# A change to a kernel

A Trainium2 kernel in raw Bass. Each change is traced through the code before it is run; then its result is given, and at the end why.

## The inputs

From the reference program:

~~~python
D_MODEL = 1024
BATCH = 1
SEQ = 2048
DEPTH = 1
CTX_LEN = 256
GRID_W = 64
RMS_EPS = 1e-6
ROPE_BASE = 10000.0
GDN_HEADS = 4
GDN_DK = 128
GDN_DV = 128
GDN_QK_W = GDN_HEADS * GDN_DK
GDN_V_W = GDN_HEADS * GDN_DV
CONV_W = 5
CHUNK = 64
N_DIR = 2
FNET_GROUPS = 4
FNET_GROUP_CH = 64
FNET_W = FNET_GROUPS * FNET_GROUP_CH
NA_HEADS = 4
NA_DH = 64
NA_W = NA_HEADS * NA_DH
WIN_R = 8
WIN_C = 16
N_BRANCH = 3
N_EXPERTS = 16
EC_CAPACITY_FACTOR = 2
D_EXPERT = 1024
IN_SPLITS = (GDN_QK_W, GDN_QK_W, GDN_V_W, GDN_V_W, N_DIR * GDN_HEADS, N_DIR * GDN_HEADS,
             FNET_W, NA_W, NA_W, NA_W, N_BRANCH * D_MODEL)
N_IN = sum(IN_SPLITS)
kernel_name = 'hybrid_gdn_fnet_natten_ec_moe_dit'
_drawn_inputs = setup_inputs
def setup_inputs(seed: int = 0) -> dict:
    key = jax.random.key(seed)
    ks = jax.random.split(key, 26)
    f32 = jnp.float32
    L, D = DEPTH, D_MODEL
    nrm = lambda k, shape, s: jax.random.normal(k, shape, f32) * s
    dt = jnp.exp(jax.random.uniform(ks[11], (L, N_DIR, GDN_HEADS), f32, math.log(1e-3), math.log(1e-1)))
    return {
        'x': nrm(ks[0], (BATCH, SEQ, D), 1.0),
        'c': nrm(ks[1], (BATCH, D), 1.0),
        'ctx': nrm(ks[2], (BATCH, CTX_LEN, D), 1.0),
        'c_ctx': nrm(ks[3], (D,), 1.0),
        'w_mod': nrm(ks[4], (L, D, 6 * D), 0.5 * D ** -0.5),
        'b_mod': nrm(ks[5], (L, 6 * D), 0.01),
        'norm1_w': 1.0 + nrm(ks[6], (L, D), 0.1),
        'norm2_w': 1.0 + nrm(ks[7], (L, D), 0.1),
        'w_in': nrm(ks[8], (L, D, N_IN), D ** -0.5),
        'conv_w': nrm(ks[9], (L, CONV_W, 2 * GDN_QK_W + GDN_V_W), CONV_W ** -0.5),
        'a_log': jnp.log(jax.random.uniform(ks[10], (L, N_DIR, GDN_HEADS), f32, 1.0, 16.0)),
        'dt_bias': dt + jnp.log(-jnp.expm1(-dt)),
        'gdn_norm_w': 1.0 + nrm(ks[12], (L, GDN_DV), 0.1),
        'na_qn_w': 1.0 + nrm(ks[13], (L, NA_DH), 0.1),
        'na_kn_w': 1.0 + nrm(ks[14], (L, NA_DH), 0.1),
        'na_rpb': nrm(ks[15], (L, NA_HEADS, 2 * WIN_R - 1, 2 * WIN_C - 1), 0.1),
        'w_br_a': nrm(ks[16], (L, GDN_V_W, D), GDN_V_W ** -0.5),
        'w_br_b': nrm(ks[17], (L, FNET_W, D), FNET_W ** -0.5),
        'w_br_c': nrm(ks[18], (L, NA_W, D), NA_W ** -0.5),
        'w_out': nrm(ks[19], (L, D, D), D ** -0.5),
        'w_router': nrm(ks[20], (L, D, N_EXPERTS), D ** -0.5),
        'w_e_gate': nrm(ks[21], (L, N_EXPERTS, D, D_EXPERT), D ** -0.5),
        'w_e_up': nrm(ks[22], (L, N_EXPERTS, D, D_EXPERT), D ** -0.5),
        'w_e_down': nrm(ks[23], (L, N_EXPERTS, D_EXPERT, D), D_EXPERT ** -0.5),
    }
def setup_inputs(seed=0):
    import zlib
    import numpy as np
    out = dict(_drawn_inputs(seed))
    spreads = {}
    factors = {'ctx': 4.319,
     'b_mod': 6.684,
     'norm2_w': 3.073,
     'a_log': 4.632,
     'gdn_norm_w': 5.456,
     'na_qn_w': 8.0,
     'na_kn_w': 8.0,
     'na_rpb': 8.0}
    for name, (base, spread) in spreads.items():
        noise = np.random.default_rng([zlib.crc32(name.encode()), seed]).standard_normal(out[name].shape)
        drawn = base * np.exp(spread * noise) if base else spread * noise
        out[name] = __import__('jax').numpy.asarray(drawn.astype(out[name].dtype))
    for name, factor in factors.items():
        out[name] = (out[name] * factor).astype(out[name].dtype)
    return out
~~~

## The kernel

This version passes the check below. Parts that the changes do not touch are left out, as marked.

~~~python
from collections import namedtuple
from contextlib import ExitStack
import numpy as np
import concourse.bass as bass
from concourse import mybir
F32 = mybir.dt.float32
U32 = mybir.dt.uint32
F32R = mybir.dt.float32r
ACT = mybir.ActivationFunctionType
ALU = mybir.AluOpType
AX_X = mybir.AxisListType.X
P = 128
D = 1024
KD = D // P
CTX = 256
SEQ = 2048
T = CTX + SEQ
NT = T // P
CT = CTX // P
LT = SEQ // P
POS = NT + CT
EPS = 1e-6
H = 4
# ... lines 24 to 27 left out
CONVO = CONVW - 2 * PAD
GRID = 64
WR, WC = 8, 16
ROWS = SEQ // GRID
DH = 64
HP = 2
# ... lines 34 to 37 left out
BLOCKS = [(0, CTX)] + [(CTX + 512 * b, 512) for b in range(4)]
NEG = -1e30
C_ID, C_ONE, C_BLK, C_ROT = 0, P, 2 * P, 3 * P
C_DIR = 4 * P
# ... lines 42 to 45 left out
C_FLIP = C_WIN + GRID
C_W = C_FLIP + P
# ... lines 48 to 51 left out
F_W = F_K2 + 2 * P
class Steps:
    def __init__(self, eng, sem, start=0):
        self.eng, self.sem, self.start, self.n = eng, sem, start, 0
    def done(self, ins):
        self.n += 1
        return ins.then_inc(self.sem, 1)
    def settle(self):
        self.eng.wait_ge(self.sem, self.start + self.n)
def hold(eng, sem):
    eng.sem_inc(sem, 1)
def sbuf(nc, c, name, shape, dt=F32):
    return c.enter_context(nc.sbuf_tensor("sb_" + name, shape, dt))
def psum(nc, c, name, shape=(P, 512), dt=F32):
    return c.enter_context(nc.psum_tensor(name, list(shape), dt))
def sems(nc, c, prefix, names):
    made = {n: nc.alloc_semaphore(prefix + "_" + n) for n in names.split()}
    def clear():
        nc.clear_and_free_semaphores(list(made.values()))
# ... lines 71 to 215 stand in the diff
NG = len(TG)
NROT = NB - 1
# ... lines 218 to 221 left out
def windows(eng, window):
    for kind in range(3):
        window((0, kind), (0, kind - 1) if kind > 0 else None, (0, kind - 2) if kind > 1 else None)
    with eng.Fori(1, H) as h:
        for kind in range(3):
# ... lines 227 to 233 stand in the diff
        cv = sbuf(nc, c, "cv", [P, CONVO])
        sl = sbuf(nc, c, "sl", [P, 3, T])
        tt = sbuf(nc, c, "turned", [P, NT, P])
        rs = sbuf(nc, c, "rsb", [P, T])
# ... lines 238 to 256 stand in the diff
                def stores(h):
                    for kind in range(2):
                        sp.wait_ge(s.rot, NROT * (2 * h + kind + 1))
                        store(h, dst[kind], sl[:, kind].rearrange("p (n c) -> p n c", c=P), s_st[kind])
                    for kind in range(2):
                        sp.wait_ge(s.trc, NG * (2 * h + kind + 1))
# ... lines 263 to 287 stand in the diff
                    last.then_inc(s.proj, 1)
                def turn_pairs(h, kind, b):
                    r = 2 * h + kind
                    t0, wd = BLOCKS[b + 1]
                    pe.wait_ge(s.nrm, r + 1)
# ... lines 293 to 300 left out
                def transpose(h, kind):
# ... lines 302 to 304 left out
                    else:
                        pe.wait_ge(s.silu, 2 * (3 * h + 3))
                    for j, (n0, cnt) in enumerate(TG):
                        wait(pe, s.trc, NG * m + max(j - 1, 0))
                        for i in range(cnt):
# ... lines 310 to 317 stand in the diff
                            turn_pairs(*two, b - 1)
                    if one and one[1] < 2:
                        sums(*one)
                    if two and two[1] > 0:
                        transpose(*two)
                windows(nc.tensor, window)
# ... lines 324 to 330 stand in the diff
                        t0, wd = BLOCKS[b]
                        if b == 0:
                            wait(act, s.cdone, t - 2)
                        act.wait_ge(s.proj, NB * t + b + 1)
                        at = t0 + PAD * (1 if b == 0 else 2)
                        nc.scalar.activation(raw[:, kind, at:at + wd], ps[:, b % BANKS, 0:wd], ACT.Copy).then_inc(s.rawp, 1)
# ... lines 337 to 355 left out
                def reciprocal_roots(h, kind):
                    r = 2 * h + kind
                    act.wait_ge(s.root, NB * (r + 1))
                    nc.scalar.activation(rs[:], rs[:], ACT.Exp, scale=-0.5).then_inc(s.rec, 1)
                def copy_turned(h, kind):
                    m = 2 * h + kind - 1
                    wait(act, s.stt, 32 * m)
                    for j, (n0, cnt) in enumerate(TG):
# ... lines 364 to 369 stand in the diff
                        activate(*one)
                    if new:
# ... lines 372 to 376 left out
                    if one and one[1] < 2:
                        reciprocal_roots(*one)
# ... lines 379 to 385 stand in the diff
                    if 0 in taps:
                        dve.wait_ge(s.rawp, NB * (t + 2))
                        wait(dve, s.silu, 2 * t)
                        if kind == 1:
                            dve.wait_ge(s.sum, NB * (2 * h + 1))
# ... lines 391 to 404 left out
                def rotate(h, kind, b):
                    t0, wd = BLOCKS[b + 1]
# ... lines 407 to 432 left out
def mixer_inputs(nc, g):
# ... lines 434 to 437 left out
    NORM = [(g.qn[:, j, 512 * b:512 * (b + 1)], 0) for j in range(HP) for b in range(NL)]
# ... lines 439 to 445 left out
        sq = sbuf(nc, c, "sqn", [P, 2, 512])
        rs = sbuf(nc, c, "rsn", [P, 2, 512])
        nw = sbuf(nc, c, "nw", [P, 2])
        ps = psum(nc, c, "z_ps", (P, 5, 512))
        pn = psum(nc, c, "zn_ps")
        pt = psum(nc, c, "zt_ps", (P, 2, 512))
        s = sems(nc, c, "mi", "w0 w1 wt blk blkc ev evc z0 z1 tok vcp acp sq sum root rec nrm st")
        s_w, s_z = [s.w0, s.w1], [s.z0, s.z1]
# ... lines 454 to 469 left out
            def _(pool):
                for n in range(NZ + len(REST)):
                    if n >= 2:
                        pool.wait_ge(s.blk, NL * (n - 1))
                    pool.dma_start(w[:, n % 2], g.w_ch[12 + n if n < NZ else REST[n - NZ][0]]).then_inc(s_w[n % 2], 16)
# ... lines 475 to 531 left out
                def root(i):
                    wd = NORM[i][0].shape[-1]
                    act.wait_ge(s.sum, i + 1)
                    if i >= 2:
                        act.wait_ge(s.nrm, i - 1)
                    nc.scalar.activation(rs[:, i % 2, 0:wd], pn[:, 0:wd], ACT.Sqrt, bias=g.eps[:, 0:1],
                                         scale=1.0 / DH).then_inc(s.root, 1)
# ... lines 539 to 569 left out
        x, y, t, acc = (sbuf(nc, c, "dec" + n, [P, NT, 8]) for n in "xyta")
        gdf = sbuf(nc, c, "gdf", [P, 2, POS, H])
        rows = sbuf(nc, c, "egrow", [POS * H, 2, P])
        ps = psum(nc, c, "dec_ps", (P, 4, POS * H))
        pt = psum(nc, c, "dect_ps")
# ... lines 575 to 577 left out
            def _(sp):
                sp.wait_ge(s.row, 1)
                sp.dma_start(g.eg_d.rearrange("d n h p -> (n h) d p"), rows[:]).then_inc(s.st, 16)
                sp.wait_ge(s.st, 16)
            @block.gpsimd
            def _(pool):
                pool.dma_start(par[:, 0], g.a_log.partition_broadcast(P)).then_inc(s.par, 16)
                pool.dma_start(par[:, 1], g.dt_bias.partition_broadcast(P)).then_inc(s.par, 16)
# ... lines 586 to 650 left out
            def _(pe):
                pe.wait_ge(s.own, 27)
                for d in range(2):
                    for j in range(2):
                        last = nc.tensor.matmul(ps[:, 2 * d + j], g.dirt(d, j), gdf[:, d].rearrange("p n h -> p (n h)"),
                                                start=True, stop=True)
                last.then_inc(s.sum, 1)
                pe.wait_ge(s.ex, 4)
                for d in range(2):
                    last = nc.tensor.transpose(pt[0:POS * H, d * P:(d + 1) * P], g.egc[:, d].rearrange("p n h -> p (n h)"), g.ident)
                last.then_inc(s.tr, 1)
def delta_rule(nc, g):
# ... lines 663 to 667 left out
    HALF = P // 2
# ... lines 669 to 676 left out
        dec, sb, dq, mt, mn, tm, qr, qk, qg, ke, kg, rb, vn, st = map(two, (
            "dec", "sb", "dq", "mt", "mn", "tm", "qr", "qk", "qg", "ke", "kgd", "rb", "vn", "st"))
        pm = [sbuf(nc, c, f"pm{d}", [P, H * HALF + WIDE - HALF]) for d in range(2)]
        after = sbuf(nc, c, "after", [P, 2, P], F32R)
# ... lines 681 to 1057 left out
def wait(eng, sem, value):
    if not isinstance(value, int) or value > 0:
        eng.wait_ge(sem, value)
def attention(nc, g):
# ... lines 1062 to 1064 left out
    KT = KEYS // P
# ... lines 1066 to 1096 left out
    with ExitStack() as c:
# ... lines 1098 to 1102 left out
        pt = sbuf(nc, c, "probs_t", [P, 2, KT, P])
# ... lines 1104 to 1111 left out
        s = sems(nc, c, "at", "v pad z rp sk bt0 qb sc cx add mx nm ex rc tp ptd pta o oe ot ote st0 st1")
        s_st = [s.st0, s.st1]
        with nc.Block() as block:
# ... lines 1115 to 1247 left out
            def _(dve):
# ... lines 1249 to 1261 left out
                def rest(i, k):
# ... lines 1263 to 1280 left out
def fourier(nc, g):
# ... lines 1282 to 1288 left out
    with ExitStack() as c:
        ft = sbuf(nc, c, "ft", [P, F_W])
        zc = sbuf(nc, c, "zc", [P, 2, 4, 512])
        zs = sbuf(nc, c, "zs", [P, 2, 2, 512])
        y = sbuf(nc, c, "yf", [P, 2, 512])
        ybt = sbuf(nc, c, "ybt", [P, 2, SEQ])
# ... lines 1295 to 1301 stand in the diff
        k2c, k2s = (ft[:, F_K2 + j * P:F_K2 + (j + 1) * P] for j in range(2))
        with nc.Block() as block:
# ... lines 1304 to 1309 stand in the diff
                sp.wait_ge(s.zst0, 16 * CH // 2)
                sp.wait_ge(s.zst1, 16 * CH // 2)
# ... lines 1312 to 1320 stand in the diff
                for n in range(N2):
                    wait(pe, s.ae, n - 1)
# ... lines 1323 to 1326 left out
                for q in range(CH):
                    wait(pe, s.m, 4 * (q - 1))
                    a, b = (ab[:, j, 2 * q:2 * q + 2].rearrange("p n c -> p (n c)") for j in range(2))
                    re, im = pz[:, q % 2, 0], pz[:, q % 2, 1]
                    nc.tensor.matmul(re, dft[0], a, start=True, stop=False)
# ... lines 1332 to 1337 stand in the diff
                        wait(pe, s.ye, q - 1)
                        for j in range(2):
# ... lines 1340 to 1342 left out
                    if q:
# ... lines 1344 to 1348 left out
                        last.then_inc(s.pq, 1)
            @block.scalar
            def _(act):
                for n in range(N2):
# ... lines 1353 to 1358 stand in the diff
                    nc.scalar.activation(y[:, q % 2], pa[:, q % 2], ACT.Copy).then_inc(s.ye, 1)
            @block.vector
            def _(dve):
                v = nc.vector
                for q in range(CH):
                    u = q % 2
                    dve.wait_ge(s.pz, q + 1)
                    wait(dve, s.zz, 2 * (q - 1))
                    tw = [t[:, 2 * q:2 * q + 2, None].broadcast_to([P, 2, FN]) for t in (twc, tws)]
# ... lines 1368 to 1373 stand in the diff
                        k1 = (2 * q + j) * LO
                        out = ybt[:].rearrange("p a (k t) -> p a k t", t=N1)[:, :, :, k1:k1 + LO]
                        v.tensor_copy(out, pq[:, q % 2, j * FN:(j + 1) * FN].rearrange("p (a k t) -> p a k t", a=2, t=LO)).then_inc(s.qe, 1)
            @block.gpsimd
            def _(pool):
                for q in range(CH):
                    u = q % 2
                    pool.wait_ge(s.m, 4 * q + 4)
                    wait(pool, (s.zst0, s.zst1)[u], 16 * (q // 2))
                    nc.gpsimd.tensor_tensor(zs[:, u, 0], zc[:, u, 0], zc[:, u, 1], ALU.subtract).then_inc(s.zz, 1)
                    nc.gpsimd.tensor_tensor(zs[:, u, 1], zc[:, u, 2], zc[:, u, 3], ALU.add).then_inc(s.zz, 1)
def merge(nc, g):
    NBK = SEQ // 512
    BT = 512 // P
    NBR = 3
# ... lines 1389 to 1391 left out
    with ExitStack() as c:
# ... lines 1393 to 1401 left out
        pr = sbuf(nc, c, "prm", [P, NBR, 512])
# ... lines 1403 to 1405 left out
        pn = [psum(nc, c, f"pnm{n}") for n in range(2)]
        s = sems(nc, c, "me", "cst ldo ldh w0 w1 w2 w3 wh wl hh hl oh ol osum sq sum root rec oa gate sig br prod add y y0 y1 held")
        s_w, s_y = [s.w0, s.w1, s.w2, s.w3], [s.y0, s.y1]
        scans = [of[:, d].rearrange("p (b h i) -> p b h i", b=BT, h=H) for d in range(2)]
        roots, squares = (of[:, d].rearrange("p (h t) -> p h t", h=H) for d in range(2))
# ... lines 1411 to 1426 left out
            def _(sp):
                sp.dma_start(gnw[:], g.gdn_norm).then_inc(s.cst, 16)
                with nc.sync.Fori(0, NBK) as b:
                    with nc.sync.Fori(0, KD) as j:
                        m = b * KD + j
                        at = nc.sync.snap(j + 0)
                        for n in range(NC):
                            sp.wait_ge(s.wl, NC * m + n + 1)
                            sp.dma_start(w[:, n], g.w_br[at] if n == WB else g.w_gates[at, :, n]).then_inc(s_w[n], 16)
# ... lines 1436 to 1513 left out
                def square(b):
                    act.wait_ge(s.osum, b + 1)
                    a(squares, ob[:, 0:H], ACT.Square).then_inc(s.sq, 1)
                def root(b, heads):
                    for h in heads:
                        act.wait_ge(s.sum, H * b + h + 1)
                        a(roots[:, h], pn[h % 2][:], ACT.Sqrt, bias=g.eps[:, 0:1], scale=1.0 / DK).then_inc(s.root, 1)
# ... lines 1521 to 1634 left out
        rows = sbuf(nc, c, "rowsm", [P, 3, D])
# ... lines 1636 to 1639 left out
        st = sbuf(nc, c, "stat", [P, 2])
        po = [[psum(nc, c, f"po{u}{n}") for n in range(2)] for u in range(2)]
        pt = [psum(nc, c, f"ptp{n}") for n in range(2)]
# ... lines 1643 to 1645 left out
        s_ld, s_x, s_st = [s.y0, s.y1], [s.x0, s.x1], [s.st0, s.st1]
# ... lines 1647 to 1662 left out
                def load_x(t, u):
                    wait(sp, s_st[u], 16 * (t - u))
                    sp.dma_start(xt[:, u], g.x[bass.ds(t * P, P)]).then_inc(s_x[u], 16)
# ... lines 1666 to 1683 left out
            def _(pool):
                with nc.gpsimd.Fori(0, LT // 2) as i:
                    for u in range(2):
                        at = nc.gpsimd.snap(i * 2 * P + u * P)
                        pool.wait_ge(s.h2, 2 * i + u + 1)
                        hold(pool, s.held)
                        pool.dma_start(g.out[bass.ds(at, P)], xt[:, u]).then_inc(s_st[u], 16)
                        pool.dma_start(g.h2_d[bass.ds(at, P)], h2[:, u]).then_inc(s_st[u], 16)
                for u in range(2):
                    pool.wait_ge(s_st[u], 16 * LT)
# ... lines 1694 to 1827 left out
        ps = psum(nc, c, "aff_ps", (P, 2, 512))
        pt = psum(nc, c, "ct_ps")
# ... lines 1830 to 1833 left out
            def _(act):
                act.wait_ge(s.own, 2)
                nc.scalar.activation(g.logits, g.logits, ACT.Exp).then_inc(s.ex, 1)
                for q in range(2):
                    act.wait_ge(s.tr, q + 1)
                    nc.scalar.activation(aff[:, q * 512:(q + 1) * 512], ps[0:2 * E, q], ACT.Copy).then_inc(s.trc, 1)
# ... lines 1840 to 1904 left out
def experts(nc, g):
    NF = FE // P
    NW = 3 * NF
    HALF = CAP // P
    RAW, CUT = NW // 2, NF
# ... lines 1910 to 1925 left out
        py = [[psum(nc, c, f"ey{a}{n}") for n in range(2)] for a in range(HALF)]
        s = sems(nc, c, "ex", "cst pick ga0 ga1 tr xh xl used wh wl sig hid hh hl yb sc0 sc1 held " + " ".join(f"w{n}" for n in range(RAW)))
        s_w = list(s[-RAW:])
# ... lines 1929 to 2120 left out
    for half in range(2):
# ... lines 2122 to 2127 left out
        before, after = (l <= m, l > m) if d == 0 else (l >= m, l < m)
        at = C_DIR + d * N_DIRT * P
# ... lines 2130 to 2139 left out
    j, col = i[:, None] % GRID, np.arange(GRID)[None, :]
# ... lines 2141 to 2149 left out
    n2 = SEQ // P
# ... lines 2151 to 2161 left out
    rope = np.stack([np.cos(ang), np.sin(ang)], axis=1).astype(np.float32)
# ... lines 2163 to 2169 left out
def layouts(i):
# ... lines 2171 to 2173 left out
    def tiles(m):
# ... lines 2175 to 2177 left out
    part = [w_in[:, a:b] for a, b in zip(cuts[:-1], cuts[1:])]
# ... lines 2179 to 2190 left out
        "w_ch": tiles(np.concatenate([q, k, v, z, qn, kn, u], axis=1)),
# ... lines 2192 to 2206 left out
def shared(tensors):
    class Shared(namedtuple("Tensors", list(tensors))):
        pass
# ... lines 2210 to 2215 stand in the diff
    "v_d": (T, 2 * P),
    "h2_d": (SEQ, D),
# ... lines 2218 to 2225 left out
def program(nc, g, stages=99):
    with ExitStack() as c:
        consts = sbuf(nc, c, "consts_sb", [P, C_W])
        eps = sbuf(nc, c, "eps_sb", [P, 1])
        g.eps = eps[:]
        g.ident, g.ones, g.blk, g.rot = (consts[:, at:at + P] for at in (C_ID, C_ONE, C_BLK, C_ROT))
        g.window = consts[:, C_WIN:C_WIN + GRID]
        g.flip = consts[:, C_FLIP:C_FLIP + P]
        g.dirt = lambda d, j: consts[:, C_DIR + (d * N_DIRT + j) * P:C_DIR + (d * N_DIRT + j + 1) * P]
        g.level = lambda d, lev: consts[:, C_LEV + (d * N_LEV + lev) * P:C_LEV + (d * N_LEV + lev + 1) * P]
# ... lines 2236 to 2250 stand in the diff
            mixer_inputs(nc, g)
            if stages >= 2.5:
# ... lines 2253 to 2262 left out
        g.top_idx = sbuf(nc, c, "top_idx", [P, CAP // P, E], U32)[:]
        merge(nc, g)
# ... lines 2265 to 2282 stand in the diff
    nc = bacc.Bacc("TRN2", target_bir_lowering=False, num_devices=1)
    arrays = {"in_" + n: a for n, a in layouts({n: np.asarray(a) for n, a in inputs.items()}).items()}
# ... lines 2285 to 2291 left out
~~~

## The check

Each version is built for the chip and then run in the instruction-level simulator with its race detector on. The run must end, and the outputs must be finite and agree with the reference within bounds. A version can fail by a data race, a semaphore race, a deadlock, NaN or inf, wrong values, a read of memory that it has not written, or a refusal by the build. The simulator fills memory that was never written with NaN and refuses most reads of bytes that still belong to an earlier tile.

## Change 1, to the kernel above

~~~diff
--- before.py
+++ after.py
@@ -71,145 +71,6 @@
         nc.all_engine_barrier()
     c.callback(clear)
     return namedtuple("Semaphores", list(made))(**made)
-def modulation(nc, g):
-    SLOTS = 6
-    with ExitStack() as c:
-        cc = sbuf(nc, c, "cc", [P, KD, 2])
-        cs = sbuf(nc, c, "cs", [P, KD, 2])
-        csb = sbuf(nc, c, "csb", [P, KD, P])
-        wcol = sbuf(nc, c, "wcol", [P, KD, 2 * D])
-        bcol = sbuf(nc, c, "bcol", [P, 2 * KD])
-        n1 = sbuf(nc, c, "n1", [P, KD])
-        wrow = sbuf(nc, c, "wrow", [P, SLOTS, 2 * D])
-        rows = sbuf(nc, c, "rows", [P, 4, D])
-        brow = sbuf(nc, c, "brow", [P, 4 * D])
-        n2 = sbuf(nc, c, "n2", [P, D])
-        ps = psum(nc, c, "mod_ps", (P, 8, 512))
-        s = sems(nc, c, "mod", "small srow wcol silu bc col row fin rowfin st used " + " ".join(f"w{n}" for n in range(SLOTS)))
-        s_w = list(s[-SLOTS:])
-        pcol = ps[:, 0, 0:4 * KD].rearrange("p (m s) -> p m s", s=2)
-        with nc.Block() as block:
-            @block.sync
-            def _(sp):
-                sp.dma_start(cc[:], g.cc).then_inc(s.small, 16)
-                sp.dma_start(bcol[:], g.b_mod_col).then_inc(s.small, 16)
-                sp.dma_start(n1[:], g.norm1).then_inc(s.small, 16)
-                sp.dma_start(wcol[:], g.w_mod_col).then_inc(s.wcol, 16)
-                for k in range(2 * KD):
-                    wait(sp, s.used, k - SLOTS + 1)
-                    sp.dma_start(wrow[:, k % SLOTS], g.w_mod_row[k]).then_inc(s_w[k % SLOTS], 16)
-                sp.wait_ge(s.rowfin, 9)
-                sp.dma_start(g.rows_d, rows[:]).then_inc(s.st, 16)
-                sp.wait_ge(s.st, 16)
-            @block.gpsimd
-            def _(pool):
-                pool.dma_start(brow[:], g.b_mod_row.partition_broadcast(P)).then_inc(s.srow, 16)
-                pool.dma_start(n2[:], g.norm2.partition_broadcast(P)).then_inc(s.srow, 16)
-            @block.scalar
-            def _(act):
-                act.wait_ge(s.small, 48)
-                nc.scalar.activation(cs[:], cc[:], ACT.Silu).then_inc(s.silu, 1)
-            @block.tensor
-            def _(pe):
-                pe.wait_ge(s.silu, 1)
-                pe.wait_ge(s.wcol, 16)
-                for m in range(2 * KD):
-                    for k in range(KD):
-                        last = nc.tensor.matmul(pcol[:, m], wcol[:, k, m * P:(m + 1) * P], cs[:, k],
-                                                start=(k == 0), stop=(k == KD - 1))
-                last.then_inc(s.col, 1)
-                pe.wait_ge(s.bc, 1)
-                pe.wait_ge(s.fin, 3)
-                for half in range(2):
-                    for k in range(KD):
-                        n = half * KD + k
-                        pe.wait_ge(s_w[n % SLOTS], 16 * (n // SLOTS + 1))
-                        for j in range(4):
-                            last = nc.tensor.matmul(ps[:, half * 4 + j], csb[:, k], wrow[:, n % SLOTS, j * 512:(j + 1) * 512],
-                                                    start=(k == 0), stop=(k == KD - 1))
-                        last.then_inc(s.used, 1)
-                    last = None
-            @block.vector
-            def _(dve):
-                own = Steps(dve, s.fin)
-                dve.wait_ge(s.silu, 1)
-                nc.vector.tensor_copy(csb[:], cs[:, :, 0:1].broadcast_to([P, KD, P])).then_inc(s.bc, 1)
-                dve.wait_ge(s.small, 48)
-                dve.wait_ge(s.srow, 32)
-                dve.wait_ge(s.col, 1)
-                own.done(nc.vector.tensor_tensor(g.mod1[:, 0], pcol[:, 0:KD], bcol[:, 0:KD, None].broadcast_to([P, KD, 2]), ALU.add))
-                own.done(nc.vector.tensor_tensor(g.mod1[:, 1], pcol[:, KD:], bcol[:, KD:, None].broadcast_to([P, KD, 2]), ALU.add))
-                own.settle()
-                own.done(nc.vector.scalar_tensor_tensor(g.mod1[:, 1], g.mod1[:, 1], 1.0, n1[:, :, None].broadcast_to([P, KD, 2]),
-                                                        ALU.add, ALU.mult))
-                own = Steps(dve, s.rowfin)
-                for half in range(2):
-                    dve.wait_ge(s.used, (half + 1) * KD)
-                    for j in range(half * 4, half * 4 + 4):
-                        own.done(nc.vector.tensor_tensor(rows[:, j // 2, (j % 2) * 512:(j % 2 + 1) * 512], ps[:, j],
-                                                         brow[:, j * 512:(j + 1) * 512], ALU.add))
-                own.settle()
-                own.done(nc.vector.scalar_tensor_tensor(rows[:, 2], rows[:, 2], 1.0, n2[:], ALU.add, ALU.mult))
-def first_norm(nc, g):
-    with ExitStack() as c:
-        sq = sbuf(nc, c, "sq", [P, 2, KD, 512])
-        rs = sbuf(nc, c, "rs", [P, 2, 512])
-        ps = psum(nc, c, "n_ps", (P, 2, 512))
-        s = sems(nc, c, "n1", "ld0 ld1 ld2 ld3 ld4 sq sum root rec mul h st")
-        ld = [s.ld0, s.ld1, s.ld2, s.ld3, s.ld4]
-        with nc.Block() as block:
-            @block.sync
-            def _(sp):
-                for b, (t0, w) in enumerate(BLOCKS):
-                    sp.dma_start(g.hT[:, :, t0:t0 + w], g.xT[:, :, t0:t0 + w]).then_inc(ld[b], 16)
-                for b, (t0, w) in enumerate(BLOCKS):
-                    sp.wait_ge(s.h, KD * (b + 1))
-                    if b:
-                        sp.dma_start(g.h_d[:, :, t0:t0 + w], g.hT[:, :, t0:t0 + w]).then_inc(s.st, 16)
-                sp.wait_ge(s.st, 16 * (len(BLOCKS) - 1))
-            @block.scalar
-            def _(act):
-                def square(b):
-                    t0, w = BLOCKS[b]
-                    act.wait_ge(ld[b], 16)
-                    wait(act, s.sum, b - 1)
-                    nc.scalar.activation(sq[:, b % 2, :, 0:w], g.hT[:, :, t0:t0 + w], ACT.Square).then_inc(s.sq, 1)
-                def root(b):
-                    w = BLOCKS[b][1]
-                    act.wait_ge(s.sum, b + 1)
-                    wait(act, s.mul, b - 1)
-                    nc.scalar.activation(rs[:, b % 2, 0:w], ps[:, b % 2, 0:w], ACT.Sqrt, bias=g.eps[:, 0:1], scale=1.0 / D).then_inc(s.root, 1)
-                def modulate(b):
-                    t0, w = BLOCKS[b]
-                    act.wait_ge(s.mul, b + 1)
-                    which = 1 if b == 0 else 0
-                    for k in range(KD):
-                        nc.scalar.activation(g.hT[:, k, t0:t0 + w], g.hT[:, k, t0:t0 + w], ACT.Identity,
-                                             bias=g.mod1[:, 0, k, which:which + 1],
-                                             scale=g.mod1[:, 1, k, which:which + 1]).then_inc(s.h, 1)
-                for b in range(len(BLOCKS) + 2):
-                    if b < len(BLOCKS):
-                        square(b)
-                    if 0 < b <= len(BLOCKS):
-                        root(b - 1)
-                    if b > 1:
-                        modulate(b - 2)
-            @block.tensor
-            def _(pe):
-                for b, (t0, w) in enumerate(BLOCKS):
-                    pe.wait_ge(s.sq, b + 1)
-                    wait(pe, s.root, b - 1)
-                    for k in range(KD):
-                        last = nc.tensor.matmul(ps[:, b % 2, 0:w], g.ones, sq[:, b % 2, k, 0:w], start=(k == 0), stop=(k == KD - 1))
-                    last.then_inc(s.sum, 1)
-            @block.vector
-            def _(dve):
-                for b, (t0, w) in enumerate(BLOCKS):
-                    dve.wait_ge(s.root, b + 1)
-                    nc.vector.reciprocal(rs[:, b % 2, 0:w], rs[:, b % 2, 0:w]).then_inc(s.rec, 1)
-                    dve.wait_ge(s.rec, b + 1)
-                    nc.vector.tensor_tensor(g.hT[:, :, t0:t0 + w], g.hT[:, :, t0:t0 + w],
-                                            rs[:, b % 2, None, 0:w].broadcast_to([P, KD, w]), ALU.mult).then_inc(s.mul, 1)
 BANKS = 3
 NB = len(BLOCKS)
 TG = [(j, min(4, NT - j)) for j in range(0, NT, 4)]
@@ -227,7 +88,7 @@
             window((h, kind), (h - (kind == 0), (kind + 2) % 3), (h - (kind < 2), (kind + 1) % 3))
     window(None, (H - 1, 2), (H - 1, 1))
     window(None, None, (H - 1, 2))
-def delta_inputs(nc, g):
+def delta_inputs(nc, g, consts, eps):
     with ExitStack() as c:
         w = sbuf(nc, c, "wq", [P, 3, KD, P])
         raw = sbuf(nc, c, "raw", [P, 3, CONVW])
@@ -238,19 +99,65 @@
         rope = sbuf(nc, c, "ropeb", [P, 2, SEQ])
         tmp = sbuf(nc, c, "tmp", [P, 512])
         cw = sbuf(nc, c, "cw", [P, H, 3, CONV])
+        cc = sbuf(nc, c, "cc", [P, KD, 2])
+        cs = sbuf(nc, c, "cs", [P, KD, 2])
+        bcol = sbuf(nc, c, "bcol", [P, 2 * KD])
+        n1 = sbuf(nc, c, "n1", [P, KD])
+        wrow = sbuf(nc, c, "wrow", [P, 2, 512])
+        acc = sbuf(nc, c, "acc", [P, 2, 512])
+        flat_sl, flat_tt = sl[:].rearrange("p a t -> p (a t)"), tt[:].rearrange("p n c -> p (n c)")
+        wcol = [flat_sl[:, i * 2 * D:(i + 1) * 2 * D] for i in range(3)] + [flat_tt[:, 0:2 * D], rs[:, 0:2 * D]]
+        SLOTS = len(wcol)
+        sqr = rope[:].rearrange("p a t -> p (a t)").rearrange("p (u k t) -> p u k t", u=2, k=4)
+        cols = cv[0:2, 0:2 * D]
         ps = psum(nc, c, "p_ps", (P, BANKS, 512))
         pn = psum(nc, c, "pn_ps", (P, 2, 512))
         pr = psum(nc, c, "pr_ps")
         pt = psum(nc, c, "pt_ps", (P, 2, 512))
-        s = sems(nc, c, "di", "w0 w1 w2 tab zero conv proj rawp cdone silu sq sum root rec nrm perm mul rot tr trc stq stk stv stt")
+        s = sems(nc, c, "di", "w0 w1 w2 tab zero conv proj rawp cdone silu sq sum root rec nrm perm mul rot tr trc stq stk stv stt "
+                 "wi0 wi1 wi2 cld small cst rest wc0 wc1 wc2 wc3 wc4 x0 x1 x2 x3 x4 eps sc used rowe colt mod nsq nadd nsumh nln nrs nmul ha hd hst "
+                 "wr0 wr1 part scaled as0 as1")
         s_w = [s.w0, s.w1, s.w2]
+        s_wc, s_x = [s.wc0, s.wc1, s.wc2, s.wc3, s.wc4], [s.x0, s.x1, s.x2, s.x3, s.x4]
+        s_wi = [s.wi0, s.wi1, s.wi2]
+        s_wr, s_as = [s.wr0, s.wr1], [s.as0, s.as1]
+        prow = [ps[0:2, 0], ps[0:2, 1], ps[0:2, 2], pr[0:2]]
+        pcol = pt[:, 0, 0:4 * KD].rearrange("p (m s) -> p m s", s=2)
+        KH = KD // 2
+        nrs = acc
         s_st = [s.stq, s.stk]
         dst = (g.q_d, g.k_d, g.kt_d, g.vt_d)
         with nc.Block() as block:
             @block.sync
             def _(sp):
+                def load_x(b):
+                    t0, wd = BLOCKS[b]
+                    sp.dma_start(g.hT[:, :, t0:t0 + wd], g.xT[:, :, t0:t0 + wd]).then_inc(s_x[b], 16)
+                sp.dma_start(cc[:], g.cc).then_inc(s.cld, 16)
+                for k in range(KD):
+                    if k == SLOTS:
+                        sp.dma_start(consts[:, 0:C_DIR], g.consts[:, 0:C_DIR]).then_inc(s.cst, 16)
+                        sp.dma_start(bcol[:], g.b_mod_col).then_inc(s.small, 16)
+                        sp.dma_start(n1[:], g.norm1).then_inc(s.small, 16)
+                        load_x(0)
+                    if k >= SLOTS:
+                        sp.wait_ge(s.used, k - SLOTS + 1)
+                    sp.dma_start(wcol[k % SLOTS], g.w_mod_col[:, k]).then_inc(s_wc[k % SLOTS], 16)
+                load_x(1)
+                sp.dma_start(w[:, 0], g.w_ch[0]).then_inc(s_wi[0], 16)
+                for b in range(2, NB):
+                    load_x(b)
+                for kind in range(1, 3):
+                    sp.dma_start(w[:, kind], g.w_ch[kind * H]).then_inc(s_wi[kind], 16)
                 sp.dma_start(cw[:], g.conv_w).then_inc(s.tab, 16)
+                sp.dma_start(consts[:, C_DIR:C_W], g.consts[:, C_DIR:C_W]).then_inc(s.rest, 16)
+                sp.wait_ge(s.nsumh, 2 * NB)
                 sp.dma_start(rope[:], g.rope).then_inc(s.tab, 16)
+                for b, (t0, wd) in enumerate(BLOCKS):
+                    if b:
+                        sp.wait_ge(s.ha, KH * (b + 1))
+                        sp.wait_ge(s.hd, KH * (b + 1))
+                        sp.dma_start(g.h_d[:, :, t0:t0 + wd], g.hT[:, :, t0:t0 + wd]).then_inc(s.hst, 16)
                 def store(h, tensor, src, sem):
                     sp.dma_start(tensor[0:NT, :, h].rearrange("n p c -> p n c"), src).then_inc(sem, 16)
                     sp.dma_start(tensor[NT:POS, :, h].rearrange("n p c -> p n c"), src[:, 0:CT]).then_inc(sem, 16)
@@ -263,25 +170,67 @@
                         store(h, dst[2 + kind], tt[:], s.stt)
                 with nc.sync.Fori(0, H) as h:
                     stores(h)
-                for sem, n in ((s.stq, 32 * H), (s.stk, 32 * H), (s.stt, 64 * H)):
+                for sem, n in ((s.stq, 32 * H), (s.stk, 32 * H), (s.stt, 64 * H), (s.hst, 16 * (NB - 1)), (s.rest, 16)):
                     sp.wait_ge(sem, n)
             @block.gpsimd
             def _(pool):
-                for kind in range(3):
-                    pool.dma_start(w[:, kind], g.w_ch[kind * H]).then_inc(s_w[kind], 16)
-                with nc.gpsimd.Fori(0, H - 1) as h:
-                    for kind in range(3):
-                        pool.wait_ge(s.proj, NB * (3 * h + kind + 1))
-                        pool.dma_start(w[:, kind], g.w_ch[kind * H + h + 1]).then_inc(s_w[kind], 16)
+                def add_squares(b):
+                    wd = BLOCKS[b][1]
+                    for j in range(2):
+                        pool.wait_ge(s.nsq, 2 * b + j + 1)
+                        nc.gpsimd.tensor_tensor(sqr[:, j, 0:2, 0:wd], sqr[:, j, 0:2, 0:wd], sqr[:, j, 2:4, 0:wd],
+                                                ALU.add).then_inc(s.nadd, 1)
+                def load_row(i):
+                    k, at = i % KD, i // KD * 512
+                    pool.dma_start(wrow[:, i % 2], g.w_mod_row[at // (2 * D) * KD + k][:, at % (2 * D):at % (2 * D) + 512]).then_inc(s_wr[i % 2], 16)
+                def row_part(i):
+                    k, j = i % KD, i // KD
+                    dst = acc[:, j % 2]
+                    pool.wait_ge(s_wr[i % 2], 16 * (i // 2 + 1))
+                    if k == 0:
+                        if j < 2:
+                            pool.wait_ge(s.nmul, 2 * NB)
+                        if j >= 2:
+                            pool.wait_ge(s_as[j % 2], 16 * (j // 2))
+                        nc.gpsimd.tensor_scalar(dst, wrow[:, i % 2], cs[:, k, 0:1], None, ALU.mult).then_inc(s.part, 1)
+                    else:
+                        nc.gpsimd.tensor_scalar(wrow[:, i % 2], wrow[:, i % 2], cs[:, k, 0:1], None, ALU.mult).then_inc(s.scaled, 1)
+                        pool.wait_ge(s.part, i)
+                        pool.wait_ge(s.scaled, i - j)
+                        nc.gpsimd.tensor_tensor(dst, wrow[:, i % 2], dst, ALU.add).then_inc(s.part, 1)
+                    pool.wait_ge(s.part, i + 1)
+                    if i + 2 < ROWP:
+                        load_row(i + 2)
+                    if k == KD - 1:
+                        pool.dma_start(g.rowp_d[:, j * 512:(j + 1) * 512], dst).then_inc(s_as[j % 2], 16)
+                ROWP = 8 * KD
+                for b in range(NB):
+                    add_squares(b)
+                tiles = [(h, kind) for h in range(H - 1) for kind in range(3)]
+                load_row(0)
+                load_row(1)
+                done = 0
+                for n, (h, kind) in enumerate(tiles):
+                    pool.wait_ge(s.proj, NB * (3 * h + kind + 1))
+                    pool.dma_start(w[:, kind], g.w_ch[kind * H + h + 1]).then_inc(s_w[kind], 16)
+                    for i in range(ROWP * n // len(tiles), ROWP * (n + 1) // len(tiles)):
+                        row_part(i)
+                for u in range(2):
+                    pool.wait_ge(s_as[u], 16 * 4)
             @block.tensor
             def _(pe):
                 def project(h, kind, b):
                     t = 3 * h + kind
                     t0, wd = BLOCKS[b]
-                    if b == 0:
-                        pe.wait_ge(s_w[kind], 16 * h + 16)
+                    if b == 0 and isinstance(h, int):
+                        pe.wait_ge(s_wi[kind], 16)
+                    elif b == 0:
+                        pe.wait_ge(s_w[kind], 16 * h)
                     bb, back = before(b)
                     pe.wait_ge(s.rawp, NB * (t + 1 - back) + bb + 1)
+                    if isinstance(t, int) and t == 0:
+                        pe.wait_ge(s.ha, KH * (b + 1))
+                        pe.wait_ge(s.hd, KH * (b + 1))
                     for k in range(KD):
                         last = nc.tensor.matmul(ps[:, b % BANKS, 0:wd], w[:, kind, k], g.hT[:, k, t0:t0 + wd],
                                                 start=(k == 0), stop=(k == KD - 1))
@@ -310,8 +259,39 @@
                             last = nc.tensor.transpose(pt[:, j % 2, i * P:(i + 1) * P],
                                                        sl[:, kind, (n0 + i) * P:(n0 + i + 1) * P], g.ident)
                         last.then_inc(s.tr, 1)
+                def mod_rows():
+                    pe.wait_ge(s.sc, 1)
+                    for k in range(KD):
+                        pe.wait_ge(s_wc[k % SLOTS], 16 * (k // SLOTS + 1))
+                        for j in range(4):
+                            last = nc.tensor.matmul(prow[j], cs[:, k], wcol[k % SLOTS][:, j * 512:(j + 1) * 512],
+                                                    start=(k == 0), stop=(k == KD - 1))
+                        last.then_inc(s.used, 1)
+                def mod_columns():
+                    pe.wait_ge(s.rowe, 4)
+                    for m in range(2 * KD):
+                        last = nc.tensor.transpose(pcol[:, m], cols[:, m * P:(m + 1) * P], g.ident[0:2, 0:2])
+                    last.then_inc(s.colt, 1)
+                def norm_sums(b):
+                    wd = BLOCKS[b][1]
+                    wait(pe, s.nln, b - 1)
+                    for j in range(2):
+                        pe.wait_ge(s.nadd, 2 * b + j + 1)
+                        for i in range(2):
+                            last = nc.tensor.matmul(pn[:, b % 2, 0:wd], g.ones, sqr[:, j, i, 0:wd],
+                                                    start=(j == 0 and i == 0), stop=(j == 1 and i == 1))
+                        last.then_inc(s.nsumh, 1)
                 def window(new, one, two):
+                    if new and not one:
+                        mod_rows()
+                        pe.wait_ge(s.cst, 16)
+                        norm_sums(0)
+                        mod_columns()
+                        norm_sums(1)
+                        norm_sums(2)
                     for b in range(NB):
+                        if new and not one and 0 < b < 3:
+                            norm_sums(b + 2)
                         if new:
                             project(*new, b)
                         if two and two[1] < 2 and b > 0:
@@ -324,7 +304,30 @@
             @block.scalar
             def _(act):
                 act.sem_inc(s.rawp, NB)
-                act.wait_ge(s.zero, 1)
+                act.wait_ge(s.cld, 16)
+                nc.scalar.activation(cs[:], cc[:], ACT.Silu).then_inc(s.sc, 1)
+                def squares(b):
+                    t0, wd = BLOCKS[b]
+                    act.wait_ge(s_x[b], 16)
+                    for j in range(2):
+                        wait(act, s.nsumh, 2 * (b - 1) + j + 1)
+                        nc.scalar.activation(sqr[:, j, :, 0:wd], g.hT[:, j * KH:(j + 1) * KH, t0:t0 + wd], ACT.Square).then_inc(s.nsq, 1)
+                def inverse_root(b):
+                    t0, wd = BLOCKS[b]
+                    act.wait_ge(s.nsumh, 2 * b + 2)
+                    wait(act, s.nmul, 2 * (b - 1))
+                    nc.scalar.activation(nrs[:, b % 2, 0:wd], pn[:, b % 2, 0:wd], ACT.Ln, bias=g.eps[:, 0:1], scale=1.0 / D).then_inc(s.nln, 1)
+                    act.wait_ge(s.nln, b + 1)
+                    nc.scalar.activation(nrs[:, b % 2, 0:wd], nrs[:, b % 2, 0:wd], ACT.Exp, scale=-0.5).then_inc(s.nrs, 1)
+                def modulate(b):
+                    t0, wd = BLOCKS[b]
+                    which = 1 if b == 0 else 0
+                    act.wait_ge(s.mod, 3)
+                    act.wait_ge(s.nmul, 2 * b + 1)
+                    for k in range(KH):
+                        nc.scalar.activation(g.hT[:, k, t0:t0 + wd], g.hT[:, k, t0:t0 + wd], ACT.Identity,
+                                             bias=g.mod1[:, 0, k, which:which + 1],
+                                             scale=g.mod1[:, 1, k, which:which + 1]).then_inc(s.ha, 1)
                 def copy_raw(h, kind, blocks):
                     t = 3 * h + kind
                     for b in blocks:
@@ -364,6 +367,24 @@
                         act.wait_ge(s.tr, NG * m + j + 1)
                         nc.scalar.activation(tt[:, n0:n0 + cnt], pt[:, j % 2, 0:cnt * P], ACT.Copy).then_inc(s.trc, 1)
                 def window(new, one, two):
+                    if new and not one:
+                        squares(0)
+                        for j in range(2):
+                            act.wait_ge(s.used, KD)
+                            nc.scalar.activation(cols[:, j * 512:(j + 1) * 512], prow[j], ACT.Copy).then_inc(s.rowe, 1)
+                        act.wait_ge(s.eps, 1)
+                        for b in range(1, NB + 2):
+                            if b < NB:
+                                squares(b)
+                            if b == NB + 1:
+                                act.wait_ge(s.zero, 1)
+                                copy_raw(*new, (0,))
+                            if b > 1:
+                                modulate(b - 2)
+                            if b <= NB:
+                                inverse_root(b - 1)
+                        copy_raw(*new, range(1, NB))
+                        return
                     if new:
                         copy_raw(*new, range(BANKS))
                     if one:
@@ -379,7 +400,30 @@
                 windows(nc.scalar, window)
             @block.vector
             def _(dve):
+                nc.vector.memset(eps[:], EPS).then_inc(s.eps, 1)
                 nc.vector.memset(raw[:], 0.0).then_inc(s.zero, 1)
+                for j in range(2, 4):
+                    dve.wait_ge(s.used, KD)
+                    nc.vector.tensor_copy(cols[:, j * 512:(j + 1) * 512], prow[j]).then_inc(s.rowe, 1)
+                own = Steps(dve, s.mod)
+                dve.wait_ge(s.small, 32)
+                dve.wait_ge(s.colt, 1)
+                own.done(nc.vector.tensor_tensor(g.mod1[:, 0], pcol[:, 0:KD], bcol[:, 0:KD, None].broadcast_to([P, KD, 2]), ALU.add))
+                own.done(nc.vector.tensor_tensor(g.mod1[:, 1], pcol[:, KD:], bcol[:, KD:, None].broadcast_to([P, KD, 2]), ALU.add))
+                own.settle()
+                own.done(nc.vector.scalar_tensor_tensor(g.mod1[:, 1], g.mod1[:, 1], 1.0, n1[:, :, None].broadcast_to([P, KD, 2]),
+                                                        ALU.add, ALU.mult))
+                own.settle()
+                for b, (t0, wd) in enumerate(BLOCKS):
+                    which = 1 if b == 0 else 0
+                    dve.wait_ge(s.nrs, b + 1)
+                    for j in range(2):
+                        part = g.hT[:, j * KH:(j + 1) * KH, t0:t0 + wd]
+                        nc.vector.tensor_tensor(part, part, nrs[:, b % 2, None, 0:wd].broadcast_to([P, KH, wd]), ALU.mult).then_inc(s.nmul, 1)
+                    dve.wait_ge(s.nmul, 2 * b + 2)
+                    for k in range(KH, KD):
+                        nc.vector.tensor_scalar(g.hT[:, k, t0:t0 + wd], g.hT[:, k, t0:t0 + wd], g.mod1[:, 1, k, which:which + 1],
+                                                g.mod1[:, 0, k, which:which + 1], ALU.mult, ALU.add).then_inc(s.hd, 1)
                 dve.wait_ge(s.tab, 32)
                 def convolve(h, kind, taps):
                     t = 3 * h + kind
@@ -1295,7 +1339,10 @@
         pa = psum(nc, c, "fa_ps", (P, 2, 512))
         pz = psum(nc, c, "fz_ps", (P, 2, 2, 512))
         pq = psum(nc, c, "fq_ps", (P, 2, 512))
-        s = sems(nc, c, "fo", "ft pa ae pz m zz zst0 zst1 re py ye pq qe st")
+        rows = sbuf(nc, c, "rows", [P, 4, D])
+        s = sems(nc, c, "fo", "ft pa ae pz m zz zst0 zst1 re py ye pq qe st rp rb rsum row")
+        parts, n2 = ybt[:].rearrange("p a t -> p (a t)"), y[:].rearrange("p a t -> p (a t)")
+        flat_rows = rows[:].rearrange("p a d -> p (a d)")
         c4 = ft[:, F_C4:F_C4 + FN]
         dft = [ft[:, F_N1 + j * P:F_N1 + (j + 1) * P] for j in range(3)]
         twc, tws = (ft[:, F_TW + j * N2:F_TW + (j + 1) * N2] for j in range(2))
@@ -1304,6 +1351,9 @@
             @block.sync
             def _(sp):
                 sp.dma_start(ft[:], g.ftab).then_inc(s.ft, 16)
+                sp.dma_start(parts, g.rowp_d).then_inc(s.rp, 16)
+                sp.dma_start(flat_rows, g.b_mod_row.partition_broadcast(P)).then_inc(s.rb, 16)
+                sp.dma_start(n2, g.norm2.partition_broadcast(P)).then_inc(s.rb, 16)
                 for q in range(CH):
                     sp.wait_ge(s.zz, 2 * q + 2)
                     sp.dma_start(g.z2_d[:, :, 2 * q:2 * q + 2].rearrange("s k n c -> k s (n c)"), zs[:, q % 2]).then_inc((s.zst0, s.zst1)[q % 2], 16)
@@ -1312,9 +1362,11 @@
                 for n in range(N2):
                     for j in range(2):
                         sp.dma_start(zin[n * LO:(n + 1) * LO, j], g.z2_d[j, :, n].rearrange("(h l) c -> l h c", l=LO)).then_inc(s.re, 16)
+                sp.wait_ge(s.row, 9)
+                sp.dma_start(g.rows_d, rows[:]).then_inc(s.st, 16)
                 sp.wait_ge(s.qe, 2 * HI // 2)
                 sp.dma_start(g.yb_d.rearrange("(a p) t -> p a t", p=P), ybt[:]).then_inc(s.st, 16)
-                sp.wait_ge(s.st, 16)
+                sp.wait_ge(s.st, 32)
             @block.tensor
             def _(pe):
                 pe.wait_ge(s.ft, 16)
@@ -1332,6 +1384,10 @@
                     nc.tensor.matmul(re, dft[2], b, start=False, stop=True)
                     nc.tensor.matmul(im, dft[0], b, start=True, stop=False)
                     nc.tensor.matmul(im, dft[1], a, start=False, stop=True).then_inc(s.pz, 1)
+                pe.wait_ge(s.rp, 16)
+                for j in range(8):
+                    wait(pe, s.row, j - 1)
+                    nc.tensor.matmul(pq[:, j % 2], g.ones, parts[:, j * 512:(j + 1) * 512], start=True, stop=True).then_inc(s.rsum, 1)
                 pe.wait_ge(s.re, 16 * 2 * N2)
                 for q in range(HI // 2 + 1):
                     if q < HI // 2:
@@ -1353,6 +1409,7 @@
                     act.wait_ge(s.pa, n + 1)
                     nc.scalar.activation(ab[:, :, n].rearrange("p s (a x) -> p a s x", a=2),
                                          pa[:, n % 2].rearrange("p (a s x) -> p a s x", a=2, s=2), ACT.Copy).then_inc(s.ae, 1)
+                act.wait_ge(s.row, 9)
                 for q in range(HI // 2):
                     act.wait_ge(s.py, q + 1)
                     wait(act, s.pq, q - 1)
@@ -1368,6 +1425,13 @@
                     for j, (part, t) in enumerate(((0, 0), (1, 1), (1, 0), (0, 1))):
                         v.tensor_tensor(zc[:, u, j].rearrange("p (n c) -> p n c", n=2), pz[:, u, part].rearrange("p (n c) -> p n c", n=2),
                                         tw[t], ALU.mult).then_inc(s.m, 1)
+                dve.wait_ge(s.rb, 32)
+                for j in range(8):
+                    dve.wait_ge(s.rsum, j + 1)
+                    at = slice(j * 512, (j + 1) * 512)
+                    v.tensor_tensor(flat_rows[:, at], pq[:, j % 2], flat_rows[:, at], ALU.add).then_inc(s.row, 1)
+                dve.wait_ge(s.row, 8)
+                v.scalar_tensor_tensor(rows[:, 2], rows[:, 2], 1.0, n2, ALU.add, ALU.mult).then_inc(s.row, 1)
                 for q in range(HI // 2):
                     dve.wait_ge(s.pq, q + 1)
                     for j in range(2):
@@ -2210,6 +2274,7 @@
     return Shared(**tensors)
 SCRATCH = {
     "rows_d": (P, 4, D),
+    "rowp_d": (P, 4 * D),
     "h_d": (P, KD, T),
     "q_d": (POS, P, H, P), "k_d": (POS, P, H, P), "kt_d": (POS, P, H, P), "vt_d": (POS, P, H, P),
     "z_d": (H, P, SEQ),
@@ -2236,15 +2301,10 @@
         g.beta, g.egc, g.esb, g.gdl = (sbuf(nc, c, n, [P, 2, POS, H])[:] for n in ("beta", "egc", "esb", "gdl"))
         g.gdh = sbuf(nc, c, "gdh", [P, 2, POS, H], F32R)[:]
         g.ab = sbuf(nc, c, "ab", [P, NT, 16])[:]
-        load_tables(nc, g, consts, eps)
         with ExitStack() as c1:
             g.mod1 = sbuf(nc, c1, "mod1", [P, 2, KD, 2])[:]
-            modulation(nc, g)
             g.hT = sbuf(nc, c1, "hT", [P, KD, T])[:]
-            first_norm(nc, g)
-            if stages < 2:
-                return
-            delta_inputs(nc, g)
+            delta_inputs(nc, g, consts, eps)
             g.qn = sbuf(nc, c1, "qn", [P, HP, SEQ])[:]
             g.kn = sbuf(nc, c1, "kn", [P, HP, T])[:]
             g.uT = sbuf(nc, c1, "uT", [P, 2, SEQ])[:]
@@ -2265,18 +2325,6 @@
         project_out(nc, g)
         choose(nc, g)
         experts(nc, g)
-def load_tables(nc, g, consts, eps):
-    with ExitStack() as c:
-        s = sems(nc, c, "tab", "ld eps")
-        with nc.Block() as block:
-            @block.sync
-            def _(sp):
-                sp.dma_start(consts[:], g.consts).then_inc(s.ld, 16)
-                sp.wait_ge(s.ld, 16)
-            @block.vector
-            def _(dve):
-                nc.vector.memset(eps[:], EPS).then_inc(s.eps, 1)
-                dve.wait_ge(s.eps, 1)
 def kernel(**inputs):
     import concourse.bacc as bacc
     from concourse.bass_utils import run_bass_kernel_spmd
~~~

### Trace

1. The hunks, in the diff's order.
 - `modulation` and `first_norm` go, with all their buffers and semaphores.
 - `delta_inputs` gains `cc, cs, bcol, n1, wrow, acc`. It aliases `wcol` (on `sl`, `tt`, `rs`), `sqr` (on `rope`), `cols` (on `cv`), `nrs` (on `acc`), `prow` (ps banks 0-2 and `pr`) and `pcol` (pt bank 0), and adds semaphores.
 - SP: loads, late `rope`, `h_d` stores, two more final waits.
 - Pool: `add_squares`, `row_part`, weight loads unrolled.
 - PE: `mod_rows`, `mod_columns`, `norm_sums`, new waits in `project`.
 - ACT: `squares`, `inverse_root`, `modulate`, a special first window.
 - DVE: eps memset, row copies, mod1, half of the modulation.
 - `fourier`: `rows`, `parts` (on `ybt`), `n2` (on `y`), a partition sum through `pq`, `rows_d` store.
 - `rowp_d` is added. `load_tables` and the early-stage return go.

2. Do the aliases fit? `sl` holds 3*2304 = 6912 floats against 3*2048. `tt` and `rs` hold 2304 each against 2048. `rope` holds 4096 = 2*4*512. `cols` needs 2048 of `cv`, whose CONVO exceeds T. PSUM is still 3+2+1+2 = 8 banks.

3. `wcol` ring, SLOTS = 5. k = 0..4 load freely, and k = 5, 6, 7 wait `used` 1, 2, 3. PE waits `s_wc` 16, then 32 for k = 5..7. Each reload follows completion of its predecessor, so the counts are unambiguous. PE needs `sc`, from ACT after `cld`, which SP issues first. Four accumulation groups are open at once, in four different banks, so no `first_mm` clears another's bits (the Trainium skill's PSUM page: per bank and quadrant).

4. `prow` is read after `used` 8: ACT takes banks 0 and 1, DVE bank 2 and `pr`. No bank is shared. `rowe` reaches 4 only with all copies, and `mod_columns` waits 4. The transposes are [2,128] to [128,2] with a 2x2 identity, after `cst`; `consts[:, 0:C_DIR]` covers ident and ones. DVE waits `colt` 1 and later reuses `cv` itself. `project` writes bank 0 after PE has waited `rowe` 4.

5. Norm pipeline, first trip. `squares(0)` waits x0; its `nsumh` thresholds of -1 and 0 are skipped. Pool waits `nsq` 1, 2 and raises `nadd` 1, 2. PE sums 2+2 slices, `nsumh` 1, 2. `squares(1)` waits 1 and 2, so each half of `sqr` is rewritten after PE read it. `inverse_root(0)` waits 2 and writes `nrs[0]`. `norm_sums(2)` waits `nln` 1, the reader of pn bank 0. `inverse_root(2)` waits `nmul` 2, DVE's two reads of `nrs[0]`.

6. Can PE and ACT block each other in the first window? ACT order: squares 1, root 0; squares 2, modulate 0, root 1; squares 3, modulate 1, root 2; squares 4, modulate 2, root 3; modulate 3, root 4; copy_raw 0, modulate 4; copy_raw 1..4. PE order: sums 0, columns, sums 1, 2, project 0, sums 3, project 1, sums 4, project 2, 3, 4.
 `squares(3)` needs `nsumh` 5 and 6, from sums 2. `squares(4)` needs 7 and 8, from sums 3, after project 0, which needs `ha` 4 and `hd` 4; modulate 0 comes earlier on ACT. Sums 4 needs `nln` 3 (root 2), and project 1 before it needs `ha` 8 (modulate 1): both precede `root(4)`. Project 3 needs `ha` 16 and, with three banks, the first block's `rawp` copy: ACT does modulate 3, then copy_raw 0. Project 4 needs `ha` 20 and copy_raw 1, both reached. No cycle.

7. DVE: `small` 32, `colt`, two adds with one PSUM input each, settle at 2, the third, settle at 3. For block b, `nrs` b+1, two multiplies, `nmul` 2b+2, then tensor_scalar on k = 4..7. ACT waits `mod` 3 and `nmul` 2b+1, then handles k = 0..3. The halves are disjoint; the operation is x*(1+scale)*n1 + shift on both engines, with `which` chosen alike. `hd` and `ha` rise by 4 a block. ACT's squares precede DVE's overwrite through `nsumh` and `nrs`.

8. Is `rope` loaded too soon? SP waits `nsumh` 10, after the last read of `sqr`; Pool and ACT writes precede it. DVE's `tab` 32 needs both `cw` and `rope`. The `h_d` stores wait both `ha` and `hd`; the final `hst` wait is 64 = 4 stores.

9. Weights. Head 0 uses `s_wi`; head h >= 1 waits `s_w[kind]` 16*h, and Pool's load number h supplies it. Each load waits `proj` 5*(3h+kind+1), after all readers. In `project`, Python ints mark the first windows only; register heads take the other branch.

10. Row parts, ROWP = 64. i = 0: `wr0` 16, `nmul` 10 (last `nrs` read), `part` 1, load 2. i = 1: scale in place, `scaled` 1 = i-j, `part` 1 then 2. i = 9 (j = 1, k = 1): scaled operations so far are 7+1 = 8 = 9-1. i = 16 waits `as0` 16, the store of j = 0. i = 63: `wr1` 16*32, no load, store 7. The final waits of 64 match four stores each. `cs` reaches Pool through `sc`, PE, DVE and `nmul`. Pool touches SBUF only, and its cores stay in their own partitions. Slices `at // 2048 * 8 + k` reproduce the old row-weight order.
 Does Pool's work block the weights? Row parts wait only for earlier norm work, DMAs and Pool's own earlier `part` and `scaled`, so `project` is delayed, never cyclic.

11. `fourier`. `rowp_d` is complete before the previous block ends. The ones matmul sums partitions of `parts`; PE waits `rp` 16, and for j the slot needs `row` j-1. DVE adds after `rb` 32, then waits `row` 8 and forms rows[2], giving 9. ACT waits `row` 9 before it writes `y`, so `n2` has been read. DVE writes `ybt` after `rsum` 8. The later `pq` writes sit behind hidden lines 1344-1348; `ye` already carries `row` 9, but their exact wait is not printed. SP's `row` 9 wait follows the zin loads, which PE and DVE row work do not wait for. `st` 32 is both stores.

12. Space in `delta_inputs`, bytes per partition, taking PAD = 2: hT 73728, w 12288, raw about 27720, cv 9224, sl 27648, tt and rs 18432, rope 16384, tmp 2048, cw 240, wrow and acc 8192, small ones 224, outer tensors about 4484. The sum is about 200612. Against about 212,800 that leaves about 12,200 for `consts`, or about 3,050 columns. C_W is 704 plus 256 for each of N_DIRT and N_LEV, so N_DIRT+N_LEV up to 9 fits. Those constants are in the left-out lines; this stays open. `rows` adds 16 KiB in `fourier`, whose total cannot be formed either.

13. Reuse of PSUM in later windows: `pn` follows ACT's own `nln` waits, `pr` and `pt` follow DVE work through `nrm` and later. `zero` is waited before the first raw copy. `eps` is waited before Ln. The late `rest` table is awaited at block end, before the decay code uses it.

14. Weighing: no race, cycle or wrong value was found. The main residual risk is SBUF space with the hidden table width, then the hidden `pq` wait. The riskiest new access is `nrs` turned into Pool's accumulator, closed by `pool.wait_ge(s.nmul, 2 * NB)`. The forecast is a pass.

Verdict before the run: it passes the check (chance of passing: 77 in 100).

### Result

The version passed the check. It also gave the right result on a Trainium2 chip.

## Why change 1 passed

A near version failed with a semaphore race:

~~~text
SemaphoreRace: SP (I-59) increments semaphore 124:di_small from 16 to 32 and is not ordered after Activation (I-1315)'s wait for it >= 16, which can be met by SP (I-52) (incremented it to 16) and also by this update: on hardware the wait may pass after either.
~~~

From that version to this one (the hunks that bear on the fault; 2 others are left out):

~~~diff
--- before.py
+++ after.py
@@ -116,8 +116,9 @@
         pt = psum(nc, c, "pt_ps", (P, 2, 512))
         s = sems(nc, c, "di", "w0 w1 w2 tab zero conv proj rawp cdone silu sq sum root rec nrm perm mul rot tr trc stq stk stv stt "
-                 "small cst rest wc0 wc1 wc2 wc3 wc4 x0 x1 x2 x3 x4 eps sc used rowe colt mod nsq nadd nsumh nln nrs nmul ha hd hst "
+                 "wi0 wi1 wi2 cld small cst rest wc0 wc1 wc2 wc3 wc4 x0 x1 x2 x3 x4 eps sc used rowe colt mod nsq nadd nsumh nln nrs nmul ha hd hst "
                  "wr0 wr1 part scaled as0 as1")
         s_w = [s.w0, s.w1, s.w2]
         s_wc, s_x = [s.wc0, s.wc1, s.wc2, s.wc3, s.wc4], [s.x0, s.x1, s.x2, s.x3, s.x4]
+        s_wi = [s.wi0, s.wi1, s.wi2]
         s_wr, s_as = [s.wr0, s.wr1], [s.as0, s.as1]
         prow = [ps[0:2, 0], ps[0:2, 1], ps[0:2, 2], pr[0:2]]
@@ -133,5 +134,5 @@
                     t0, wd = BLOCKS[b]
                     sp.dma_start(g.hT[:, :, t0:t0 + wd], g.xT[:, :, t0:t0 + wd]).then_inc(s_x[b], 16)
-                sp.dma_start(cc[:], g.cc).then_inc(s.small, 16)
+                sp.dma_start(cc[:], g.cc).then_inc(s.cld, 16)
                 for k in range(KD):
                     if k == SLOTS:
@@ -302,5 +305,5 @@
             def _(act):
                 act.sem_inc(s.rawp, NB)
-                act.wait_ge(s.small, 16)
+                act.wait_ge(s.cld, 16)
                 nc.scalar.activation(cs[:], cc[:], ACT.Silu).then_inc(s.sc, 1)
                 def squares(b):
@@ -404,5 +407,5 @@
                     nc.vector.tensor_copy(cols[:, j * 512:(j + 1) * 512], prow[j]).then_inc(s.rowe, 1)
                 own = Steps(dve, s.mod)
-                dve.wait_ge(s.small, 48)
+                dve.wait_ge(s.small, 32)
                 dve.wait_ge(s.colt, 1)
                 own.done(nc.vector.tensor_tensor(g.mod1[:, 0], pcol[:, 0:KD], bcol[:, 0:KD, None].broadcast_to([P, KD, 2]), ALU.add))
~~~

The easiest place to break was the first wait on ACT. SP issues `sp.dma_start(cc[:], g.cc)`, then at `k == SLOTS` loads `bcol` and `n1` before its first `sp.wait_ge(s.used, k - SLOTS + 1)`. Nothing orders those loads after ACT's wait.

In the near version the three loads shared `small` and ACT waited for 16. The message names exactly this: the update from 16 to 32 (I-59) is not ordered after Activation's wait, which I-52 should meet. I-59 is likely the `bcol` load, as the next increment in issue order.

The rule is in the message and in the Trainium skill's DMA page: a DMA's 16 increments come from engines that finish independently, so two DMAs in flight on one semaphore can fill an intermediate threshold before the first has landed. Silu could then read part of `cc` early (not run).

Here `.then_inc(s.cld, 16)` with `act.wait_ge(s.cld, 16)` leaves one DMA as the only source. `small` keeps two loads and one wait, `dve.wait_ge(s.small, 32)`, for their full sum, so no partial count decides anything.

The later accesses are held by `used`, `nsumh`, `nmul`, `ha` and `hd`. The result on the chip agrees.

The trace in hindsight. The forecast was right. Steps 3 to 10 carried it, with the wait chains for the `wcol` ring, the first window and Pool's accumulator. Step 3 noted that `sc` comes "from ACT after `cld`", and step 7 noted `small` 32, but neither asked whether another load could meet those waits, which is the risk the near version shows. Steps 2 and 12 assumed hidden widths, step 11 left the hidden `pq` wait open, and steps 6 and 13 relied on unprinted waits. The result settles the space doubt, since the version was built, and the checker found no fault at `pq`.

To carry over. When loads are moved into one block and share a DMA semaphore, check every wait below the full sum: each later load on that semaphore must be ordered after the wait or after the loads that the wait counts have landed, or the early wait needs a semaphore of its own.
